# A change to a kernel

A Trainium2 kernel in Tile. Each change is traced through the code before it is run; then its result is given, and at the end why.

## The inputs

From the reference program:

~~~python
D_MODEL = 1024
BATCH = 1
SEQ = 256
DEPTH = 2
CHUNK = 64
Q_BLOCK = 128
N_A_LAYERS = DEPTH // 2
N_B_LAYERS = DEPTH - N_A_LAYERS
RWKV_HEAD = 64
RWKV_HEADS = D_MODEL // RWKV_HEAD
DECAY_LORA = 64
ICLR_LORA = 64
GATE_LORA = 160
LNX_EPS = 64e-5
MLA_HEADS = 16
QK_NOPE = 64
QK_ROPE = 32
V_HEAD = 64
Q_LORA = 384
KV_LORA = 256
ROPE_THETA = 10000.0
NEG_INF = -1e30
D_FF = 2816
CONV_W = 3
NORM_EPS = 1e-6
ROPE_THETA_2 = 500000.0
ROPE_FRACTION = 4
N_MIXERS = 2
DIFF_HEAD_DIM = 64
DIFF_HEADS = D_MODEL // (2 * DIFF_HEAD_DIM)
DIFF_V_DIM = 2 * DIFF_HEAD_DIM
DSA_HEAD_DIM = 64
DSA_HEADS = D_MODEL // DSA_HEAD_DIM
DSA_Q_RANK = D_MODEL // 4
IDX_HEADS = 8
IDX_DIM = 64
TOPK_MAX = 256
D_FF_2 = 4 * D_MODEL
N_DIFF_LAYERS = (DEPTH + 1) // 2
N_DSA_LAYERS = DEPTH // 2
_drawn_inputs = setup_inputs
def setup_inputs(seed=0):
    out = dict(first_inputs(seed))
    for name, value in second_inputs(seed + 1).items():
        if name != "x":
            out[name + "_2"] = value
    return out
def setup_inputs(seed=0):
    import zlib
    import numpy as np
    out = dict(_drawn_inputs(seed))
    spreads = {}
    factors = {'ffn_conv_b': 4.873,
     'a_w1': 6.473,
     'a_w2': 6.807,
     'norm_mix_2': 4.338,
     'norm_mlp_2': 3.507,
     'diff_q_norm_2': 8.0,
     'diff_k_norm_2': 8.0,
     'diff_lam_q1_2': 4.913,
     'diff_lam_k1_2': 8.0,
     'diff_subln_2': 5.899,
     'dsa_cq_norm_2': 7.153,
     'dsa_q_norm_2': 8.0,
     'dsa_k_norm_2': 8.0}
    for name, (base, spread) in spreads.items():
        noise = np.random.default_rng([zlib.crc32(name.encode()), seed]).standard_normal(out[name].shape)
        drawn = base * np.exp(spread * noise) if base else spread * noise
        out[name] = __import__('jax').numpy.asarray(drawn.astype(out[name].dtype))
    for name, factor in factors.items():
        out[name] = (out[name] * factor).astype(out[name].dtype)
    return out
~~~

## The kernel

This version passes the check below. Parts that the changes do not touch are left out, as marked.

~~~python
# ... lines 1 to 5 stand in the diff
from concourse import mybir
F32 = mybir.dt.float32
F32R = mybir.dt.float32r
I32 = mybir.dt.int32
AF = mybir.ActivationFunctionType
OP = mybir.AluOpType
AX = mybir.AxisListType
T = 256
D = 1024
F1 = 2816
F2 = 4096
EPS = 1e-6
SLOTS = 45
class Feeder:
    def __init__(self, k, plan, raw_ahead=8, split_ahead=6):
        self.k, self.plan = k, plan
        self.raw, self.parts = {}, {}
        self.n_dma = self.n_split = self.n_used = 0
        self.raw_ahead, self.split_ahead = raw_ahead, split_ahead
        self.cap = len(plan)
        self.lo_pool = False
    def prime(self):
        self._dma_to(self.raw_ahead)
    def _dma_to(self, n):
        k = self.k
        while self.n_dma < min(n, len(self.plan)):
            i = self.n_dma
            (nk, w), pieces = self.plan[i]
            t = k.slot([128, nk, w])
            for c0, c1, src in pieces:
                k.nc.sync.dma_start(t[:, :, c0:c1], src)
            self.raw[i] = t
            self.n_dma += 1
    def _split_to(self, n):
        k = self.k
        while self.n_split < min(n, len(self.plan)):
            i = self.n_split
            shape = [128, *self.plan[i][0]]
            self._dma_to(i + 1)
            raw = self.raw.pop(i)
            hi, lo = k.slot(shape, F32R), k.slot(shape, F32R)
            k.nc.scalar.activation(hi, raw, AF.Copy)
            (k.nc.gpsimd if self.lo_pool else k.nc.vector).tensor_tensor(lo, raw, hi, op=OP.subtract)
            self.parts[i] = (hi, lo)
            self.n_split += 1
            self._dma_to(i + 1 + self.raw_ahead)
    def get(self):
# ... lines 53 to 55 left out
        return self.parts.pop(i)
# ... lines 57 to 61 left out
def plan_b(w, rows, cols, width=512, rk=2):
    out = []
    for c0 in range(0, cols, width):
        for kt in range(0, rows // 128, rk):
            out.append(unit(w, kt * 128, min(rk, rows // 128 - kt), c0, width))
# ... lines 67 to 69 left out
class K:
    def __init__(self, ctx, tc):
# ... lines 72 to 78 left out
        self.bg = []
        self.stage = "s"
    def name(self, s):
        self.uid += 1
        return f"{self.stage}_{s}_{self.uid}"
    def slot(self, shape, dt=F32, tag="s4"):
        return self.slots.tile(shape, dt, name=self.name("slot"), tag=tag)
# ... lines 86 to 107 left out
    def sumsq(self, parts, n):
        nc = self.nc
        ss = self.sm(len(parts))
        for i, p in enumerate(parts):
# ... lines 112 to 139 left out
    def feat_tiles(self, nkt=8):
        g = (nkt + 3) // 4
        return ([self.slot([128, 4, T], F32R) for _ in range(g)],
                [self.slot([128, 4, T], F32R) for _ in range(g)])
# ... lines 144 to 148 left out
    def gemm_b(self, *args, **kw):
        for _ in self.gemm_b_steps(*args, **kw):
            pass
    def gemm_b_steps(self, nkt, widths, lhs, done, rk=2, tail=0, head=0, before_b1=None):
        W = self.W
        for h, width in enumerate(widths):
            ps = [self.acc()[:, :width], self.acc()[:, :width]]
            steps = [(k0, min(rk, nkt - k0)) for k0 in range(0, nkt, rk)]
            def mms(b, chunk, kt0, n):
                hi, lo = chunk
                for i in range(n):
                    kt = kt0 + i
                    lh, ll = lhs(kt, b)
                    self.mm3(ps[b], lh, ll, hi[:, i, :], lo[:, i, :], kt == 0, kt == nkt - 1)
                if kt0 + n == nkt:
                    done(h, b, ps[b])
            nh = min(head, len(steps)) if h == 0 else 0
            nt = min(tail, len(steps) - nh) if h == len(widths) - 1 else 0
            if nh:
                ch = []
                for s in steps[:nh]:
                    ch.append(W.get())
                    mms(0, ch[-1], *s)
                    yield
                if before_b1:
                    before_b1()
                for c, s in zip(ch, steps[:nh]):
                    mms(1, c, *s)
                    yield
                W.advance()
            elif h == 0 and before_b1:
                before_b1()
            for s in steps[nh:len(steps) - nt]:
                c = W.get()
                for b in (0, 1):
                    mms(b, c, *s)
                W.advance()
                yield
            if nt:
                ch = []
                for s in steps[len(steps) - nt:]:
                    ch.append(W.get())
                    mms(0, ch[-1], *s)
                    yield
                for c, s in zip(ch, steps[len(steps) - nt:]):
                    mms(1, c, *s)
                    yield
                W.advance()
    def tick(self, n=1):
        while n and self.bg:
            try:
                next(self.bg[0])
                n -= 1
            except StopIteration:
                self.bg.pop(0)
    def drain(self):
        while self.bg:
            self.tick()
    def weave(self, gens, every=1, n=1):
        gens, i = list(gens), 0
        while gens:
            for g in list(gens):
                try:
                    next(g)
                except StopIteration:
                    gens.remove(g)
            i += 1
            if i % every == 0:
                self.tick(n)
    def load_x(self, src):
        self.x = []
        for b in range(2):
            t = self.consts.tile([128, D], F32, name=f"x{b}")
            self.nc.scalar.dma_start(t, src[b * 128:(b + 1) * 128, :])
            self.x.append(t)
# ... lines 224 to 238 left out
    class PostNorm:
        def __init__(self, k, g):
            self.k, self.g = k, g
            self.ss = [k.sm(2, tag="pss", bufs=4) for _ in range(2)]
            self.t = [k.slot([128, D]) for _ in range(2)]
        def half(self, h, b, m):
            k = self.k
            k.sq_part(m, self.ss[b][:, h:h + 1], D)
            c = slice(h * 512, (h + 1) * 512)
            k.nc.vector.tensor_tensor(self.t[b][:, c], m, self.g[:, c], op=OP.mult)
            if h == 1:
                r = k.rstd(self.ss[b])
                for c in (slice(0, 512), slice(512, D)):
                    k.nc.vector.scalar_tensor_tensor(k.x[b][:, c], self.t[b][:, c], r, k.x[b][:, c],
                                                     op0=OP.mult, op1=OP.add)
    class Add:
        def __init__(self, k):
            self.k = k
        def half(self, h, b, m):
            c = slice(h * 512, (h + 1) * 512)
            self.k.nc.vector.tensor_tensor(self.k.x[b][:, c], m, self.k.x[b][:, c], op=OP.add)
    def load_rows_t(self, pieces, name):
        nc = self.nc
        n = sum(r for _, r in pieces)
# ... lines 263 to 272 left out
    def conv_consts(self, l):
        nf = F1 // 128
        rows = [(self.a["ffn_conv_w"][l, j].rearrange("(f p) -> f p", p=128), nf) for j in range(3)]
        rows.append((self.a["ffn_conv_b"][l].rearrange("(f p) -> f p", p=128), nf))
        return self.load_rows_t(rows, f"conv{l}").rearrange("p (j f) -> p j f", j=4)
    def hid_tiles(self, nf):
        n = (nf + 3) // 4
        return ([self.slot([128, 4, T], F32R) for _ in range(n)],
                [self.slot([128, 4, T], F32R) for _ in range(n)])
    def gemm_a(self, hi, lo, out):
        wt = [self.W.get() for _ in range(2)]
        for j in range(2):
            c = slice(j * 128, (j + 1) * 128)
            o = out[:, j * T:(j + 1) * T]
# ... lines 287 to 290 left out
    def conv_ffn_in(self, l, hi, lo, cw):
# ... lines 292 to 294 left out
        for p in range(nf // 2):
# ... lines 296 to 298 left out
            box = self.slot([128, 2, 512])
            gc, hd = box[:, 0], box[:, 1]
            for j in range(2):
                f = 2 * p + j
                o = j * T
                nc.scalar.activation(gc[:, o:o + T], pg[:, o:o + T], AF.Identity, scale=cw[:, 2, f:f + 1],
                                     bias=cw[:, 3, f:f + 1])
                for s in (1, 2):
                    nc.vector.scalar_tensor_tensor(gc[:, o + s:o + T], pg[:, o:o + T - s], cw[:, 2 - s, f:f + 1],
                                                   gc[:, o + s:o + T], op0=OP.mult, op1=OP.add)
# ... lines 309 to 318 left out
    def mlp_in(self, hi, lo):
# ... lines 320 to 322 left out
        for p in range(nf // 2):
            pu = self.acc()
            self.gemm_a(hi, lo, pu)
            box = self.slot([128, 2, 512])
            u, hd = box[:, 0], box[:, 1]
# ... lines 328 to 336 left out
    def hid_lhs(self, H):
        HH, HL = H
# ... lines 339 to 352 left out
    def ffn(self, l, tail=4):
# ... lines 354 to 360 left out
        H = self.conv_ffn_in(l, hi, lo, cw)
        pn = self.PostNorm(self, g3)
        ps = {}
        self.gemm_b(F1 // 128, [512, 512], self.hid_lhs(H), pn.half, tail=tail)
    def mlp(self, i, tail=4):
# ... lines 366 to 370 left out
        H = self.mlp_in(hi, lo)
        self.gemm_b(F2 // 128, [512, 512], self.hid_lhs(H), self.Add(self).half, tail=tail)
    def rope_setup(self):
# ... lines 374 to 381 left out
        box = self.slot([128, 8, 48])
        ang, n, r, inv = (box[:, i].rearrange("p (b f) -> p b f", b=2) for i in range(4))
        pos = box[:, 4, :4].rearrange("p (k b) -> p k b", k=2)
# ... lines 385 to 463 left out
    def attend(self, b, score, V, scale, sel, OH, OL):
# ... lines 465 to 478 left out
        def part2(pr, e):
# ... lines 480 to 484 left out
            if pr[0] % 8 == 5:
                g = pr[0] // 8
                pv = po[g].rearrange("p (k t) -> p k t", k=4)
                h = OH[g][:, :, b * 128:(b + 1) * 128]
                nc.scalar.activation(h, pv, AF.Copy)
                nc.vector.tensor_tensor(OL[g][:, :, b * 128:(b + 1) * 128], pv, h, op=OP.subtract)
        return self.lagged(pairs, part1, part2)
    @staticmethod
    def lagged(items, part1, part2, lag=2):
        st = []
        for it in items:
            st.append((it, part1(it)))
# ... lines 497 to 500 left out
    def feat_lhs(self, H, L):
        return lambda kt, b: (H[kt // 4][:, kt % 4, b * 128:(b + 1) * 128],
                              L[kt // 4][:, kt % 4, b * 128:(b + 1) * 128])
    def plan_mla(self):
        A = self.a
# ... lines 506 to 508 left out
    def mla(self):
# ... lines 510 to 532 left out
        def lat_norm(b, ps, n, g, nk, hi, lo):
# ... lines 534 to 537 left out
            later.append(lambda: self.transpose_split(c, hi, lo, b, range(nk)))
# ... lines 539 to 546 left out
        self.gemm_b(8, [288], self.feat_lhs(KH, KL), kv_done, rk=3)
        self.gemm_b(8, [384], self.feat_lhs(QH, QL), q_done)
        for f in later:
            f()
        V = [self.slot([128, D]) for _ in range(2)]
        KF = [[self.slot([128, 8, 96]) for _ in range(2)] for _ in range(2)]
        QF = [[self.slot([128, 8, 96]) for _ in range(2)] for _ in range(2)]
        KT = [self.slot([128, 4, T]) for _ in range(4)]
        QT = [self.slot([128, 4, T]) for _ in range(4)]
# ... lines 556 to 566 left out
        def up_done(h, b, ps):
# ... lines 568 to 573 left out
            later.append(lambda: to_feature(KF, KT, h, b))
        self.gemm_b(2, [512] * 4, self.feat_lhs(CH, CL), up_done)
        def qu_done(h, b, ps):
# ... lines 577 to 580 left out
            later.append(lambda: to_feature(QF, QT, h, b))
            later.pop(0)()
        self.gemm_b(3, [384] * 4, self.feat_lhs(DH, DL), qu_done)
        for f in later:
            f()
        OH, OL = self.feat_tiles()
# ... lines 587 to 589 left out
        for b in range(2):
            self.attend(b, score, lambda kb, hd: V[kb][:, hd * 64:hd * 64 + 64], 96.0 ** -0.5, None, OH, OL)
        pn = self.PostNorm(self, self.bcast(A["norm_g"][1, 1], D))
        self.gemm_b(8, [512, 512], self.feat_lhs(OH, OL), pn.half, tail=2)
    class QK:
        def __init__(self, k, g):
# ... lines 596 to 611 left out
            self.T = [k.slot([128, 4, T]) for _ in range(2)]
# ... lines 613 to 627 left out
        def flip(self, h, b):
# ... lines 629 to 633 left out
            o = self.T[h][:, :, b * 128:(b + 1) * 128]
# ... lines 635 to 639 left out
        def head(self, hd, lo, hi):
            return self.T[hd // 8][(hd % 2) * 64:(hd % 2) * 64 + 64, hd // 2 % 4, lo:hi]
    def plan_diff(self):
        return plan_b(self.a["diff_w_in_2"][0], D, 3 * D) + plan_b(self.a["diff_w_out_2"][0], D, D)
    def diff(self):
# ... lines 645 to 667 left out
        V = [self.slot([128, D]) for _ in range(2)]
        def done(h, b, ps):
# ... lines 670 to 675 left out
        self.gemm_b(8, [512] * 6, self.feat_lhs(hi, lo), done)
        OH, OL = self.feat_tiles()
        for b in range(2):
# ... lines 679 to 681 left out
            def part1(j):
                es, rs = [], []
                for c in range(2):
                    ps = self.tp()
                    for i in range(2):
                        hd = 2 * (2 * j + i) + c
                        nc.tensor.matmul(ps[:, i * 256:i * 256 + nk], Q.head(hd, b * 128, b * 128 + 128),
                                         Kk.head(hd, 0, nk), start=True, stop=True)
# ... lines 690 to 692 left out
                    es.append(e)
                    rs.append(r)
# ... lines 695 to 700 left out
            def part2(j, a):
# ... lines 702 to 708 left out
                if j % 2 == 1:
# ... lines 710 to 717 left out
                    for i in range(4):
                        c = slice(i * 128, i * 128 + 128)
# ... lines 720 to 723 left out
            for q in range(2):
                self.transpose_split(so[q], OH[q:q + 1], OL[q:q + 1], b, range(4))
        self.gemm_b(8, [512, 512], self.feat_lhs(OH, OL), self.Add(self).half, tail=2)
    def plan_dsa(self):
        w = self.a["dsa_w_in_2"][0]
        out = []
        for kt in range(0, 8, 2):
            r = w[kt * 128:(kt + 2) * 128].rearrange("(k p) n -> p k n", p=128)
            out.append(((2, 328), [(0, 256, r[:, :, :256]), (256, 328, r[:, :, 2304:2376])]))
# ... lines 733 to 735 left out
    def dsa(self):
# ... lines 737 to 746 left out
        V = [self.slot([128, D]) for _ in range(2)]
        IQ = self.slot([128, 4, T])
        IK = self.slot([128, 2, 2, T])[:, 0]
        wi = [self.sm(8, tag="w_idx", bufs=2) for _ in range(2)]
# ... lines 751 to 753 left out
        def first(h, b, ps):
# ... lines 755 to 771 left out
            later.append(flip)
        self.gemm_b(8, [328], self.feat_lhs(hi, lo), first)
# ... lines 774 to 777 left out
        self.gemm_b(8, [512, 512], self.feat_lhs(hi, lo), k_done)
# ... lines 779 to 787 left out
        self.gemm_b(2, [512], self.feat_lhs(CH, CL), iq_done)
# ... lines 789 to 792 left out
        self.gemm_b(2, [512, 512], self.feat_lhs(CH, CL), q_done)
# ... lines 794 to 799 left out
        for b in range(2):
            nk = 128 * (b + 1)
            box = self.slot([128, 4, 256])
            sc, wk, md = box[:, 0, :nk], box[:, 1, :nk], box[:, 2, :nk]
            for j, (i, s) in enumerate(((0, 0), (0, 1), (1, 0), (1, 1))):
                ps = self.tp()
                rows = slice(64 * s, 64 * s + 64)
# ... lines 807 to 821 left out
            for rnd in range(8):
                nc.vector.max(m8, cur)
                nc.vector.match_replace(wk, m8, cur, -3.2e38)
                cur = wk
            nc.vector.tensor_scalar(md, wk, -3.2e38, -1e30, op0=OP.not_equal, op1=OP.mult)
            sel.append(md)
# ... lines 828 to 832 left out
        self.gemm_b(8, [512, 512], self.feat_lhs(hi, lo), v_done)
        OH, OL = self.feat_tiles()
        def score(hd, b, o, nk):
            nc.tensor.matmul(o, Q.head(hd, b * 128, b * 128 + 128), Kk.head(hd, 0, nk), start=True, stop=True)
        for b in range(2):
            self.attend(b, score, lambda kb, hd: V[kb][:, hd * 64:hd * 64 + 64], 0.125, sel[b], OH, OL)
        self.gemm_b(8, [512, 512], self.feat_lhs(OH, OL), self.Add(self).half, tail=2)
# ... lines 840 to 844 left out
    def rwkv_consts(self):
# ... lines 846 to 849 left out
        self.S0 = [self.slot([128, 2, 4, 128])[:, 0] for _ in range(1)]
        box = self.slot([128, 8, 128])
        self.S0.append(box[:, :4, :])
        for t in self.S0:
            nc.gpsimd.memset(t, 0.0)
        t = box[:, 4]
# ... lines 856 to 859 left out
        f = box[:, 5].rearrange("p (b n) -> p b n", b=2)
# ... lines 861 to 864 left out
        m = box[:, 6:8].rearrange("p a (m n) -> p (a m) n", m=2)
# ... lines 866 to 869 left out
        m = cp.tile([128, 32], F32, name="tri32")
        for q in range(4):
            p = slice(32 * q, 32 * q + 32)
            nc.vector.tensor_scalar(m[p], jp[p, p], 0.0, None, op0=OP.is_gt)
        self.tri32 = m
        pi = cp.tile([128, 1], I32, name="part_i")
        nc.gpsimd.iota(pi, pattern=[[1, 1]], base=0, channel_multiplier=1)
        nc.vector.tensor_scalar(pi, pi, 16, None, op0=OP.bitwise_and)
        eo = cp.tile([128, 2], F32, name="even_odd")
        nc.vector.tensor_copy(eo[:, 1:2], pi)
        nc.vector.tensor_scalar(eo[:, 1:2], eo[:, 1:2], 1.0 / 16.0, None, op0=OP.mult)
        nc.vector.tensor_scalar(eo[:, 0:1], eo[:, 1:2], -1.0, 1.0, op0=OP.mult, op1=OP.add)
        self.even, self.odd = eo[:, 0:1], eo[:, 1:2]
    def rwkv(self):
        nc, W, A = self.nc, self.W, self.a
        g0 = self.bcast(A["norm_g"][0, 0], D)
        mu = self.load_rows_t([(A["a_mu"][0].rearrange("i (k p) -> (i k) p", p=128), 48)], "mu")
        mu = mu.rearrange("p (i k) -> p i k", i=6)
        ahead = W.raw_ahead, W.split_ahead
        W.raw_ahead, W.split_ahead = 5, 3
        W.lo_pool = True
        W.prime()
        w1 = self.slot([128, 8, 128])
        nc.sync.dma_start(w1[:, :, :64], A["a_w1"][0].rearrange("(k p) n -> p k n", p=128))
        nc.sync.dma_start(w1[:, :, 64:], A["a_a1"][0].rearrange("(k p) n -> p k n", p=128))
        lora2 = {}
        for n in ("w", "a"):
            t = self.slot([128, D])
            nc.sync.dma_start(t[:64], A[f"a_{n}2"][0])
            nc.sync.dma_start(t[64:65], A[f"a_{n}0"])
            lora2[n] = t
        self.rwkv_consts()
        hf = [self.slot([128, 4, T]) for _ in range(2)]
        for b in range(2):
            h = self.pre_norm(b, g0)
            for g in range(2):
                p = self.tp()
                for i in range(4):
                    kt = 4 * g + i
                    nc.tensor.transpose(p[:, i * 128:(i + 1) * 128], h[:, kt * 128:(kt + 1) * 128], self.ident)
                nc.scalar.activation(hf[g][:, :, b * 128:(b + 1) * 128], p.rearrange("p (k t) -> p k t", k=4),
                                     AF.Copy)
        xx = [self.slot([128, 4, T]) for _ in range(2)]
# ... lines 913 to 920 stand in the diff
                                               op0=OP.mult, op1=OP.add)
            return t
        def split(t):
            hi = [self.slot([128, 4, T], F32R) for _ in range(2)]
            lo = [self.slot([128, 4, T], F32R) for _ in range(2)]
            for g in range(2):
                nc.scalar.activation(hi[g], t[g], AF.Copy)
                nc.vector.tensor_tensor(lo[g], t[g], hi[g], op=OP.subtract)
            return hi, lo
        raw = {}
        def project(n, parts):
# ... lines 932 to 938 stand in the diff
                p = self.tp()
                for kt in range(8):
                    nc.tensor.matmul(p[:64, :T], w1[:, kt, 64 * i:64 * i + 64], x[kt // 4][:, kt % 4], start=kt == 0,
                                     stop=kt == 7)
                    if kt % 4 == 3:
                        yield
                nc.scalar.activation(hid[:64, i], p[:64, :T], AF.Copy if i else AF.Tanh)
            nc.vector.memset(hid[64:65, 0:2], 1.0)
        def gate_in(hid):
            g1 = [self.slot([128, 4, 160]) for _ in range(2)]
            for j in range(2):
                nc.sync.dma_start(g1[j], A["a_g1"][0, 512 * j:512 * (j + 1)].rearrange("(k p) n -> p k n", p=128))
            xg = shifted(5)
            yield
            pg = self.tp()
            for c0, c1 in ((0, 128), (128, 160)):
                o = pg[:c1 - c0, :T] if c0 == 0 else pg[:c1 - c0, T:]
                for kt in range(8):
                    nc.tensor.matmul(o, g1[kt // 4][:, kt % 4, c0:c1], xg[kt // 4][:, kt % 4], start=kt == 0,
                                     stop=kt == 7)
                    if kt % 4 == 3:
                        yield
            nc.scalar.activation(hid[:, 2], pg[:, :T], AF.Sigmoid)
# ... lines 962 to 979 stand in the diff
        nc.sync.dma_start(g2a, A["a_g2"][0, :128])
        nc.sync.dma_start(g2b[:32], A["a_g2"][0, 128:])
        self.rope_setup()
        OH, OL = self.feat_tiles()
# ... lines 984 to 1000 stand in the diff
        for i, n in enumerate(names):
            v = self.a[n].rearrange("a h n -> a (h n)") if n == "a_r_k" else self.a[n]
            v = v[0, 512 * H:512 * (H + 1)]
            self.nc.sync.dma_start(t[:, i], bass.AP(tensor=v.tensor, offset=v.offset, ap=[[0, 128], [1, 512]]))
        return [t[:, i:i + 1, :].to_broadcast([128, 2, 512]) for i in range(len(names))]
    def rwkv_decay(self, H, E, hid, lora2):
        nc = self.nc
        cols = slice(512 * H, 512 * (H + 1))
        sl = lambda: self.slot([128, 2, 512])
        SG, AA = sl(), sl()
        for i, (n, t) in enumerate((("w", SG), ("a", AA))):
            for b in range(2):
                p = self.acc()
                nc.tensor.matmul(p, hid[:65, i, b * 128:(b + 1) * 128], lora2[n][:65, cols], start=True, stop=True)
                nc.scalar.activation(t[:, b], p, AF.Sigmoid)
                yield
        EP, EN, EA = sl(), sl(), sl()
        for b in range(2):
            p = self.acc()
            nc.tensor.matmul(p, self.cum_m, SG[:, b], start=True, stop=True)
            nc.vector.scalar_tensor_tensor(EA[:, b], SG[:, b], self.dec_c, p, op0=OP.mult, op1=OP.add)
            nc.scalar.activation(EP[:, b], p, AF.Exp)
            nc.scalar.activation(EN[:, b], p, AF.Exp, scale=-1.0)
            yield
        nc.scalar.activation(EA, EA, AF.Exp)
        pf = self.tp()
        for ft in range(4):
            for b in range(2):
                nc.tensor.matmul(pf[:, ft * 64:(ft + 1) * 64], SG[:, b, ft * 128:(ft + 1) * 128], self.f_cols[:, b],
                                 start=b == 0, stop=b == 1)
        f = self.sm(4, tag="f4", bufs=2)
        nc.scalar.activation(f, pf[:, :256].rearrange("p (f n) -> p f n", f=4)[:, :, 0], AF.Exp)
        E.update(SG=SG, AA=AA, EP=EP, EN=EN, EA=EA, f=f)
    def rwkv_keys(self, H, E, raw):
        nc = self.nc
        k_k, k_a = self.rwkv_vecs(H, "a_k_k", "a_k_a")
        heads = lambda t: t.rearrange("p b (h n) -> p (b h) n", h=8)
        K_, AA, EN, EA, SQ = raw["k"][H], E["AA"], E["EN"], E["EA"], E["SG"]
        KK, t1 = self.slot([128, 2, 512]), self.slot([128, 2, 512])
        nc.vector.tensor_tensor(KK, K_, k_k, op=OP.mult)
        nc.scalar.activation(SQ, KK, AF.Square)
        nc.vector.scalar_tensor_tensor(t1, AA, -1.0, k_a, op0=OP.add, op1=OP.mult)
        nc.vector.tensor_tensor(AA, AA, EN, op=OP.mult)
        yield
        ss, rn = self.sm(16), self.sm(16)
        nc.vector.tensor_reduce(ss, heads(SQ), axis=AX.X, op=OP.add)
        nc.gpsimd.tensor_scalar(rn, ss, 1e-24, None, op0=OP.max)
        nc.gpsimd.tensor_tensor(rn, rn, self.mhalf, op=OP.pow)
        yield
        nc.vector.scalar_tensor_tensor(K_, t1, 1.0, K_, op0=OP.add, op1=OP.mult)
        nc.vector.tensor_tensor(EN, K_, EN, op=OP.mult)
        yield
        nc.vector.tensor_tensor(heads(KK), heads(KK), self.over_cols(rn, 64), op=OP.mult)
        nc.vector.scalar_tensor_tensor(EA, KK, -1.0, EA, op0=OP.mult, op1=OP.mult)
        nc.vector.tensor_tensor(AA, KK, AA, op=OP.mult)
        yield
        F = []
        for t in (EA, AA, EN):
            F.append(self.feat_major(t))
            yield
        E.update(F=F, B=AA, Kt=EN)
    def feat_major(self, src):
        nc = self.nc
        t = self.slot([128, 4, T])
        for b in range(2):
            p = self.tp()
            for ft in range(4):
                nc.tensor.transpose(p[:, ft * 128:(ft + 1) * 128], src[:, b, ft * 128:(ft + 1) * 128], self.ident)
            nc.scalar.activation(t[:, :, b * 128:(b + 1) * 128], p.rearrange("p (f t) -> p f t", f=4), AF.Copy)
        return t
    @staticmethod
    def hb(b, hd):
        return (hd % 2) * 8 + b * 4 + hd // 2
    def rwkv_base_init(self):
        nc = self.nc
        self.Y32 = self.slot([128, 2, 512])
# ... lines 1077 to 1094 stand in the diff
            rows = slice(sub * 64, sub * 64 + 64)
            for b in range(2):
                for ft in range(4):
                    o = (b * 4 + ft) * 32
                    for i in range(4):
                        s = slice(32 * i, 32 * i + 32)
                        c = slice(128 * b + 32 * i, 128 * b + 32 * i + 32)
                        nc.tensor.matmul(p[s, o:o + 32], F[1][rows, ft, c], F[0][rows, ft, c], start=True, stop=True)
            nc.vector.tensor_tensor(M32[:, sub * 8:sub * 8 + 8], p[:, :256].rearrange("p (h c) -> p h c", h=8),
                                    self.over_heads(self.tri32, 8), op=OP.mult)
            yield
        Dv = Dt[:, :, :16].rearrange("p j h -> p h j")
# ... lines 1107 to 1115 stand in the diff
            lv = L[:, r, :, :r].rearrange("p k (o m) -> p k o m", o=1).to_broadcast([128, 2, r, r])
            xv = X16[:, :r, :, :r].rearrange("p c k m -> p k c m")
            nc.vector.tensor_tensor(pv, lv, xv, op=OP.mult)
            nc.vector.tensor_reduce(X16[:, :r, :, r].rearrange("p c k -> p k c"), pv, axis=AX.X, op=OP.add)
# ... lines 1120 to 1141 stand in the diff
        nc.vector.scalar_tensor_tensor(Y32[:, :, 16:], yh, self.odd, pz[:, :256].rearrange("p (h c) -> p h c", h=16),
                                       op0=OP.mult, op1=OP.add)
        E["Y32"] = Y32
    def rwkv_scores(self, E, b, rhs, kind):
        nc = self.nc
        F = E["F"]
        tok = slice(128 * b, 128 * b + 128)
        S = {}
        st = [self.slot([128, 2, 4, 128]) for _ in range(2)]
        for t in st:
            nc.gpsimd.memset(t[64:, :, :, :64], 0.0)
        tri = self.tri64[:, 2 * kind:2 * kind + 1]
        for q, (sub, f0) in enumerate(((0, 0), (1, 0), (0, 2), (1, 2))):
            s = st[q // 2][:, q % 2]
            rows = slice(sub * 64, sub * 64 + 64)
            p = self.tp()
            for j in range(2):
                ft = f0 + j
                for m in range(2):
                    o = (2 * j + m) * 128
                    nc.tensor.matmul(p[:, o:o + 128], F[m + 1][rows, ft, tok], rhs(ft, rows),
                                     start=True, stop=True)
                    S[2 * ft + sub, m] = s[:, 2 * j + m]
            pv = p.rearrange("p (m t) -> p m t", m=4)
            nc.scalar.activation(s[:64, :, 64:], pv[:64, :, 64:], AF.Copy)
            nc.vector.tensor_tensor(s[:64, :, :64], pv[:64, :, :64], tri[:64].to_broadcast([64, 4, 64]), op=OP.mult)
            nc.vector.tensor_tensor(s[64:, :, 64:], pv[64:, :, 64:], tri[64:].to_broadcast([64, 4, 64]), op=OP.mult)
            yield
        return S
    def rwkv_solve(self, H, b, E, V):
        nc = self.nc
        F = E["F"]
        tok = slice(128 * b, 128 * b + 128)
        M = yield from self.rwkv_scores(E, b, lambda ft, rows: F[0][rows, ft, tok], 0)
        pr, pu = self.acc(), self.tp()
        for hd in range(8):
            c = slice(hd * 64, hd * 64 + 64)
            nc.tensor.matmul(pr[:, c], M[hd, 1], V[:, b, c], start=hd == 0, stop=False, skip_group_check=True)
        if b:
            for ft in range(4):
                c = slice(ft * 128, ft * 128 + 128)
                nc.tensor.matmul(pr[:, c], F[0][:, ft, tok], E["S0"][:, ft], start=False, stop=False,
                                 skip_group_check=True)
        RU = self.slot([128, 2, 512])
        Rs, U = RU[:, 0], RU[:, 1]
        for i in range(4):
            s = slice(32 * i, 32 * i + 32)
            if i:
                for hd in range(8):
                    c = slice(hd * 64, hd * 64 + 64)
# ... lines 1192 to 1194 left out
            yield
            for hd in range(8):
                c = slice(hd * 64, hd * 64 + 64)
                nc.tensor.matmul(pu[s, c], E["Y32"][s, self.hb(b, hd), :], Rs[s, c], start=True, stop=True)
            nc.vector.tensor_copy(U[s], pu[s])
            yield
        E["U", b] = U
        if b == 0:
            pS = self.tp()
            for ft in range(4):
                c = slice(ft * 128, ft * 128 + 128)
                nc.tensor.matmul(pS[:, c], E["Kt"][:, 0, c], V[:, 0, c], start=True, stop=False)
                nc.tensor.matmul(pS[:, c], E["B"][:, 0, c], U[:, c], start=False, stop=True)
            pv = pS.rearrange("p (f v) -> p f v", f=4)
            S0 = E["S0"] = self.S0[H]
            for sub in range(2):
                r = slice(sub * 64, sub * 64 + 64)
                nc.vector.tensor_tensor(S0[r, :, r], pv[r, :, r],
                                        E["f"][r].rearrange("p (f o) -> p f o", o=1).to_broadcast([64, 4, 64]),
                                        op=OP.mult)
    def rwkv_query(self, H, E, raw, hid, g2):
        nc = self.nc
        cols = slice(512 * H, 512 * (H + 1))
        r_k, lnx_w = self.rwkv_vecs(H, "a_r_k", "a_lnx_w")
        lnx_b, = self.rwkv_vecs(H, "a_lnx_b")
        heads = lambda t: t.rearrange("p b (h n) -> p (b h) n", h=8)
        R, V, EP = raw["r"][H], raw["v"][H], E["EP"]
        nc.vector.tensor_tensor(EP, R, EP, op=OP.mult)
        yield
        E["RT"] = self.feat_major(EP)
        yield
        rk = self.slot([128, 2, 512])
        nc.gpsimd.tensor_tensor(rk, E["Kt"], r_k, op=OP.mult)
        nc.vector.tensor_tensor(rk, EP, rk, op=OP.mult)
        bon = self.sm(16)
        nc.vector.tensor_reduce(bon, heads(rk), axis=AX.X, op=OP.add)
        T2, G = self.slot([128, 2, 512]), self.slot([128, 2, 512])
        for b in range(2):
            p = self.acc()
            nc.tensor.matmul(p, hid[:, 2, b * 128:(b + 1) * 128], g2[0][:, cols], start=True, stop=False)
            nc.tensor.matmul(p, hid[:32, 3, b * 128:(b + 1) * 128], g2[1][:32, cols], start=False, stop=True)
            nc.scalar.activation(G[:, b], p, AF.Copy)
            yield
        nc.gpsimd.tensor_tensor(heads(T2), heads(V), self.over_cols(bon, 64), op=OP.mult)
        nc.gpsimd.tensor_tensor(T2, T2, lnx_b, op=OP.add)
        nc.gpsimd.tensor_tensor(T2, T2, G, op=OP.mult)
        nc.gpsimd.tensor_tensor(G, G, lnx_w, op=OP.mult)
        E.update(T2=T2, G=G)
    def rwkv_out(self, H, b, E, V, OH, OL):
        nc = self.nc
        U, RT = E["U", b], E["RT"]
        Aq = yield from self.rwkv_scores(E, b, lambda ft, rows: RT[rows, ft, b * 128:(b + 1) * 128], 1)
        py = self.acc()
# ... lines 1248 to 1253 stand in the diff
                c = slice(ft * 128, ft * 128 + 128)
                nc.tensor.matmul(py[:, c], RT[:, ft, b * 128:(b + 1) * 128], E["S0"][:, ft], start=False, stop=True,
                                 skip_group_check=True)
        yield
        hv = lambda t: t.rearrange("p (h n) -> p h n", h=8)
        sl = self.slot([128, 2, 512])
        yc, sq = sl[:, 0], sl[:, 1]
        m, v, r = self.sm(8), self.sm(8), self.sm(8)
        nc.vector.tensor_reduce(m, hv(py), axis=AX.X, op=OP.add)
        nc.vector.tensor_scalar(m, m, 1.0 / 64.0, None, op0=OP.mult)
        nc.vector.tensor_tensor(hv(yc), hv(py), self.over_cols(m, 64), op=OP.subtract)
        nc.scalar.activation(sq, yc, AF.Square, scale=0.125)
        yield
        nc.vector.tensor_reduce(v, hv(sq), axis=AX.X, op=OP.add)
        nc.gpsimd.tensor_scalar(v, v, 64e-5, None, op0=OP.add)
        nc.gpsimd.tensor_tensor(r, v, self.mhalf[:, :8], op=OP.pow)
        nc.vector.tensor_tensor(yc, yc, E["G"][:, b], op=OP.mult)
        nc.vector.tensor_tensor(hv(yc), hv(yc), self.over_cols(r, 64), op=OP.mult)
        nc.vector.tensor_tensor(yc, yc, E["T2"][:, b], op=OP.add)
        self.transpose_split(yc, [OH], [OL], b, range(4))
STAGES = ["rwkv", "ffn0", "mla", "ffn1", "diff", "mlp0", "dsa", "mlp1"]
def tile_kernel(tc, names, aps, stages=tuple(STAGES)):
    with ExitStack() as ctx:
        k = K(ctx, tc)
        k.a = dict(zip(names, aps))
        out = aps[len(names)]
        x = k.a["x"].rearrange("b t d -> (b t) d")
        o = out.rearrange("b t d -> (b t) d")
        plans = {"rwkv": lambda: k.plan_rwkv(), "mla": lambda: k.plan_mla(), "diff": lambda: k.plan_diff(),
                 "dsa": lambda: k.plan_dsa(), "ffn0": lambda: k.plan_ffn(0), "ffn1": lambda: k.plan_ffn(1),
                 "mlp0": lambda: k.plan_mlp(0), "mlp1": lambda: k.plan_mlp(1)}
        runs = {"rwkv": lambda: k.rwkv(), "mla": lambda: k.mla(), "diff": lambda: k.diff(),
                "dsa": lambda: k.dsa(), "ffn0": lambda: k.ffn(0), "ffn1": lambda: k.ffn(1),
                "mlp0": lambda: k.mlp(0), "mlp1": lambda: k.mlp(1)}
        plan = []
        for s in stages:
            plan += plans[s]()
        k.load_x(x)
        k.W = Feeder(k, plan)
        k.setup()
        for s in stages:
            k.stage = s
# ... lines 1296 to 1306 left out
def kernel(**inputs):
    import numpy as _np
    import concourse.bacc as _bacc
    import concourse.tile as _tile
    from concourse import mybir as _mybir
    from concourse.bass_utils import run_bass_kernel_spmd as _run
    nc = _bacc.Bacc("TRN2", target_bir_lowering=False, num_devices=1)
    arrays, args = {}, []
    for name in _INS:
        a = _np.ascontiguousarray(inputs[name])
        arrays[f"in_{name}_dram"] = a
        args.append(nc.dram_tensor(f"in_{name}_dram", a.shape, _mybir.dt.from_np(a.dtype), kind="ExternalInput").ap())
    for i, (shape, dtype) in enumerate(_OUTS):
        dt = _mybir.dt.from_np(_np.dtype(dtype))
        args.append(nc.dram_tensor(f"out_{i}_dram", shape, dt, kind="ExternalOutput").ap())
# ... lines 1322 to 1326 left out
~~~

## The check

Each version is built for the chip and then run in the instruction-level simulator with its race detector on. The run must end, and the outputs must be finite and agree with the reference within bounds. A version can fail by a data race, a semaphore race, a deadlock, NaN or inf, wrong values, a read of memory that it has not written, or a refusal by the build. The simulator fills memory that was never written with NaN and refuses most reads of bytes that still belong to an earlier tile. Tile gives a tile its slot at its first write; tiles of one tag take their slots in the order in which the code first writes them, while other ready work may be reordered; a deadlock over slots is found when the kernel is built.

## Change 1, to the kernel above

~~~diff
--- before.py
+++ after.py
@@ -1,5 +1,6 @@
 import math
 from contextlib import ExitStack
+from itertools import islice
 import numpy as np
 import concourse.bass as bass
 import concourse.tile as tile
@@ -913,8 +914,8 @@
         for g in range(2):
             nc.vector.tensor_tensor(xx[g][:, :, 1:], hf[g][:, :, :T - 1], hf[g][:, :, 1:], op=OP.subtract)
             nc.vector.tensor_scalar(xx[g][:, :, 0:1], hf[g][:, :, 0:1], -1.0, None, op0=OP.mult)
-        def shifted(i):
-            t = [self.slot([128, 4, T]) for _ in range(2)]
+        def shifted(i, t=None):
+            t = t or [self.slot([128, 4, T]) for _ in range(2)]
             for kt in range(8):
                 g, q = divmod(kt, 4)
                 nc.vector.scalar_tensor_tensor(t[g][:, q], xx[g][:, q], mu[:, i, kt:kt + 1], hf[g][:, q],
@@ -932,7 +933,7 @@
             raw[n] = [self.slot([128, 2, 512]) for _ in range(2)]
             def done(h, b, ps):
                 nc.scalar.activation(raw[n][h][:, b], ps, AF.Copy)
-            self.bg.append(self.gemm_b_steps(8, [512, 512], self.feat_lhs(*parts), done))
+            return self.gemm_b_steps(8, [512, 512], self.feat_lhs(*parts), done)
         def lora_in(hid):
             for i, n in ((0, 3), (1, 4)):
                 x = shifted(n)
@@ -962,18 +963,20 @@
             nc.scalar.activation(hid[:32, 3], pg[:32, T:], AF.Sigmoid)
         hid = self.slot([128, 4, T])
         E = [{}, {}]
-        project("k", split(shifted(1)))
+        self.bg.append(project("k", split(shifted(1))))
         self.weave([lora_in(hid)])
+        self.bg.append(gate_in(hid))
         self.weave([self.rwkv_decay(H, E[H], hid, lora2) for H in range(2)])
         xv = split(shifted(2))
         self.drain()
-        project("v", xv)
+        self.bg.append(project("v", xv))
         self.weave([self.rwkv_keys(H, E[H], raw) for H in range(2)])
-        self.bg.append(gate_in(hid))
+        def last():
+            shifted(0, xx)
+            yield from project("r", split(xx))
+        self.bg.append(last())
         self.rwkv_base_init()
         self.weave([self.rwkv_base(H, E[H]) for H in range(2)])
-        self.drain()
-        project("r", split(shifted(0)))
         self.weave([self.rwkv_solve(H, 0, E[H], raw["v"][H]) for H in range(2)])
         self.drain()
         g2a, g2b = self.slot([128, D]), self.slot([128, D])
@@ -984,17 +987,14 @@
         def first_out(H):
             yield from self.rwkv_query(H, E[H], raw, hid, (g2a, g2b))
             yield from self.rwkv_out(H, 0, E[H], raw["v"][H], OH[H], OL[H])
-        self.w_o_ticks = 0
         self.weave([self.rwkv_solve(H, 1, E[H], raw["v"][H]) for H in range(2)] + [first_out(H) for H in range(2)])
         W.raw_ahead, W.split_ahead = ahead
         W.lo_pool = False
         pn = self.PostNorm(self, self.bcast(A["norm_g"][0, 1], D))
-        self.bg.append(self.gemm_b_steps(8, [512, 512], self.feat_lhs(OH, OL), pn.half, head=4, tail=2))
-        for H in range(2):
-            for _ in self.rwkv_out(H, 1, E[H], raw["v"][H], OH[H], OL[H]):
-                if len(self.bg) and self.w_o_ticks < 4:
-                    self.tick()
-                    self.w_o_ticks += 1
+        w_o = self.gemm_b_steps(8, [512, 512], self.feat_lhs(OH, OL), pn.half, head=4, tail=2)
+        self.bg.append(islice(w_o, 4))
+        self.weave([self.rwkv_out(H, 1, E[H], raw["v"][H], OH[H], OL[H]) for H in range(2)])
+        self.bg.append(w_o)
         self.drain()
     def rwkv_vecs(self, H, *names):
         t = self.slot([128, 2, 512])
@@ -1077,18 +1077,18 @@
         self.base_t = []
         for H in range(2):
             box = [self.slot([128, 2, 16, 32]) for _ in range(2)]
-            Dt, Moff, P1z = box[0][:, 0], box[0][:, 1], box[1][:, 0]
-            X16 = box[1][:, 1].rearrange("p c (k r) -> p c k r", k=2)
-            for t in (Dt, Moff, P1z, X16):
+            Dt, Moff = box[0][:, 0], box[0][:, 1]
+            X16 = box[1][:, 0].rearrange("p c (k r) -> p c k r", k=2)
+            for t in (Dt, Moff, X16):
                 nc.gpsimd.memset(t, 0.0)
             for r in range(16):
                 nc.gpsimd.memset(X16[:, r, :, r:r + 1], 1.0)
-            self.base_t.append((Dt, Moff, P1z, X16))
+            self.base_t.append((Dt, Moff, X16, box[1][:, 1].rearrange("p a b -> p (a b)")))
     def rwkv_base(self, H, E):
         nc = self.nc
         F = E["F"]
-        Dt, Moff, P1z, X16 = self.base_t[H]
-        wk, Xc = self.slot([128, 2, 512]), self.slot([128, 2, 512])
+        Dt, Moff, X16, Lf = self.base_t[H]
+        Xc = self.slot([128, 2, 512])
         M32, Y32 = (t.rearrange("p (h c) -> p h c", h=16) for t in (Xc[:, 0], self.Y32[:, H]))
         for sub in range(2):
             p = self.tp()
@@ -1107,9 +1107,9 @@
         nc.vector.tensor_scalar(Dv, M32[:, :, :16], self.even, None, op0=OP.mult)
         nc.vector.scalar_tensor_tensor(Dv, M32[:, :, 16:], self.odd, Dv, op0=OP.mult, op1=OP.add)
         nc.vector.tensor_scalar(Moff[:, :, 16:], M32[:, :, 16:], self.even, None, op0=OP.mult)
-        L = wk[:, 0].rearrange("p (t k s) -> p t k s", t=16, k=2)
-        nc.vector.transpose(wk[:, 0], Dt.rearrange("p a b -> p (a b)"))
-        prod = wk[:, 1, :2 * 15 * 15].rearrange("p (k n) -> p k n", k=2)
+        L = Lf.rearrange("p (t k s) -> p t k s", t=16, k=2)
+        nc.vector.transpose(Lf, Dt.rearrange("p a b -> p (a b)"))
+        prod = Xc[:, 1, :2 * 15 * 15].rearrange("p (k n) -> p k n", k=2)
         nc.vector.tensor_copy(X16[:, 0, :, 1], L[:, 1, :, 0])
         for r in range(2, 16):
             pv = prod[:, :, :r * r].rearrange("p k (c m) -> p k c m", c=r)
@@ -1120,22 +1120,22 @@
             if r % 2:
                 yield
         Xv, Yc = (Xc[:, i].rearrange("p (c h) -> p c h", c=16) for i in range(2))
-        nc.vector.tensor_copy(wk[:, 0].rearrange("p (r k c) -> p r k c", r=16, k=2), X16.rearrange("p c k r -> p r k c"))
+        nc.vector.tensor_copy(Lf.rearrange("p (r k c) -> p r k c", r=16, k=2), X16.rearrange("p c k r -> p r k c"))
         nc.vector.transpose(Xc[:, 0], X16.rearrange("p a b c -> p (a b c)"))
-        nc.vector.transpose(Xc[:, 1], wk[:, 0])
+        nc.vector.transpose(Xc[:, 1], Lf)
         yield
         p1 = self.tp()
         for h in range(16):
             for i in range(4):
                 s = slice(32 * i, 32 * i + 32)
                 nc.tensor.matmul(p1[s, h * 16:(h + 1) * 16], Moff[s, h, :], Xv[s, :, h], start=True, stop=True)
-        nc.vector.tensor_copy(P1z[:, :, :16], p1[:, :256].rearrange("p (h c) -> p h c", h=16))
+        nc.vector.tensor_copy(Dt[:, :, :16], p1[:, :256].rearrange("p (h c) -> p h c", h=16))
         yield
         pz = self.tp()
         for h in range(16):
             for i in range(4):
                 s = slice(32 * i, 32 * i + 32)
-                nc.tensor.matmul(pz[s, h * 16:(h + 1) * 16], P1z[s, h, :], Yc[s, :, h], start=True, stop=True)
+                nc.tensor.matmul(pz[s, h * 16:(h + 1) * 16], Dt[s, h, :], Yc[s, :, h], start=True, stop=True)
         yield
         yh = Yc[:, :, :16].rearrange("p c h -> p h c")
         nc.vector.tensor_scalar(Y32[:, :, :16], yh, self.even, None, op0=OP.mult)
@@ -1248,6 +1248,8 @@
         for hd in range(8):
             c = slice(hd * 64, hd * 64 + 64)
             nc.tensor.matmul(py[:, c], Aq[hd, 1], V[:, b, c], start=hd == 0, stop=False, skip_group_check=True)
+        for hd in range(8):
+            c = slice(hd * 64, hd * 64 + 64)
             nc.tensor.matmul(py[:, c], Aq[hd, 0], U[:, c], start=False, stop=not b, skip_group_check=True)
         if b:
             for ft in range(4):
~~~

### Trace

**1. The hunks.**
- Import of `islice`.
- `shifted(i, t=None)` may write into a given pair of tiles.
- `project` returns the generator instead of queueing it.
- `gate_in` is queued before the decay weave. `last()` replaces the drained `project("r", ...)` and writes into `xx`.
- W_o: `islice(w_o, 4)` goes in the background, the two `rwkv_out(H, 1, ...)` are woven, then `w_o` is queued again.
- Base: `P1z` and `wk` are dropped. `Lf` is `box[1][:, 1]`, `prod` moves to `Xc[:, 1]`, and `Dt[:, :, :16]` takes the p1 result.
- `rwkv_out`: one loop over `hd` becomes two, on bank `py`.

**2. `shifted(0, xx)`.** The call is `scalar_tensor_tensor(t[g][:, q], xx[g][:, q], mu, hf[g][:, q])`, so out equals in0 exactly, with no shifted overlap. Does anyone still need `xx`? Its readers are shifted(1), (3), (4), (2) and (5). Shifted(5) sits in `gate_in`, queued behind k. `self.drain()` before `project("v", xv)` finishes it, and `last` is appended later. The old difference is dead by then. `t = t or [...]` sees a non-empty list, and `split(xx)` reads the updated tiles.

**3. Names in `raw`.** `raw["k"]` is set at the first `project` and drained before keys. `raw["v"]` is set before keys. `raw["r"]` appears only when `last` first advances. It is read in `rwkv_query`, after the drain that follows solve 0. The queue is FIFO, so v is complete before `last` starts.

**4. Ticks.** k has 8 yields. The lora weave gives 5 ticks (4 yields plus the ending trip). Decay gives 7: three go to k, and in the fourth k stops and `gate_in` makes its first step; three more follow, then the drain. v has 8 yields and the keys weave gives 8 ticks, so all v matmuls are traced. Base has 2 + 7 + 3 = 12 yields, hence 13 ticks; `last` needs 9 calls and finishes inside base.

**5. `gate_in` beside decay.** It writes `hid[:, 2]` and `hid[:32, 3]`; decay reads `hid[:65, 0..1]`. These are disjoint. `pg` is held over yields. Its second group starts only after the first has all 8 kt, so the start that clears bits in quadrant 0 harms no open sum. Decay's `pf` is another tile, written and read with no yield between. Readers of `hid[:, 2]` come much later, in query.

**6. Slots, taking 45 of one size.** With `raw_ahead` 5 and `split_ahead` 3, the feeder holds about 5 + 6, plus 2 for the chunk in use. Lines 53 to 61 are left out, so this is an estimate.
- After decay: S0 2, hid 1, hf 2, xx 2, raw k 2, decay 10, g1 and xg 4, feeder 11 = 34. `shifted(2)` and its split add at most 5, giving 39.
- Keys (as before the change): 7 + raw k 2 + 10 + xv 4 + raw v 2 + feeder 13 + vecs 2 + KK/t1 4 = 44.
- Base: 7 + raw v 2 + EP, AA, EN and F for two halves 12 + Y32 1 + boxes 4 + Xc 2 = 28, with feeder 11 = 39. In `last`, hf dies and xx dies as the four split tiles come, leaving 39. Raw r 2 and the current chunk 2 give 43.

The base phase stays below the keys phase, which the change leaves alone.

**7. Final weave slots.** S0 2, V 2, OH/OL 4, U 2, F[1], F[2] 4, RT 2, T2/G 4 = 20. Two halves of `st` add 4, and PostNorm `t[0]` 1, perhaps the broadcast 1: 26. Four held chunks are 8 and raw 8 with the restored lookahead: 42. `sl` comes after `st` has its last read, so they do not add. This is nearer the limit than before by 2, but under it. Scratch in `sq_part` is in unseen lines.

**8. `Lf` and `Dt`.** `Lf` is not memset. Is it read before being written? `nc.vector.transpose(Lf, Dt...)` writes all 16·32 = 512 columns first. `X16` is `box[1][:, 0]`, so the copy from `X16` to `Lf` touches different halves, and L's last reader is the r = 15 product, earlier on VectorE. Tile draws the dependencies.

`Dt`: the memset zeros all of it, and `Dv` writes columns :16 only, so 16: stays zero as in `P1z`. Its reader, the transpose into `Lf`, precedes `tensor_copy(Dt[:, :, :16], p1...)`. The pz matmul then sees exactly `P1z`'s content.

**9. `prod` in `Xc[:, 1]`.** Size 2·225 = 450 of 512. M32 is `Xc[:, 0]`, another half. At r = 2, `pv` uses 4 columns per k; at r = 15, 225. Each is written by `tensor_tensor` before the reduce. `transpose(Xc[:, 1], Lf)` comes after the last reduce, and `Yc` reads only that result.

**10. `islice(w_o, 4)`.** `rk=2`, `nkt=8` gives 4 steps and `nh` = 4. The four items are mms(0, ...) on steps 0 to 3, reading OH/OL columns 0:128, written by `first_out`. A fifth `next` on the islice raises without advancing `w_o`. The weave has 7 trips, so the slice empties. Columns 128:256 are read only after `bg.append(w_o)`, behind both `transpose_split` calls.

**11. PSUM in that weave.** Two `py` plus `ps[0]` are 3 acc tiles; `ps[1]` is first written afterwards. In code order the earlier weave has two `pr` and two `py` open in its ninth trip, so four acc banks are likely. Scores' tp tiles do not cross yields.

**12. `py` order.** The start at hd = 0 clears the bank's bits on all quadrants. hd 1 to 7 of the V loop find clear bits in their own 64 columns and overwrite; the U loop then adds. The Trainium skill's PSUM page gives this rule: only the first matmul in a bank clears, and later groups on disjoint columns overwrite. The `if b` part still adds last, so the sums are equal.

**13. Weighing.** No data fault is found. The riskiest new access is the reuse of `Dt` as the pz operand, closed by the full memset and by `Dv` touching only `:16`. The residual risk is a slot deadlock in the final weave through unseen feeder or PostNorm scratch. The forecast is a pass.

Verdict before the run: it passes the check (chance of passing: 85 in 100).

### Result

The version passed the check.

## Why change 1 passed

A near version read memory that it had not written, or went out of bounds:

~~~text
RuntimeError: Attempt to read data for sbuf tensor rwkv_slot_253_1804 (id: 202) accessed memory that's potentially conflicting with
  - rwkv_slot_152_680 (line 85, 
~~~

From that version to this one:

~~~diff
--- before.py
+++ after.py
@@ -1,4 +1,5 @@
 import math
 from contextlib import ExitStack
+from itertools import islice
 import numpy as np
 import concourse.bass as bass
@@ -991,6 +992,8 @@
         W.lo_pool = False
         pn = self.PostNorm(self, self.bcast(A["norm_g"][0, 1], D))
-        self.bg.append(self.gemm_b_steps(8, [512, 512], self.feat_lhs(OH, OL), pn.half, head=4, tail=2, before_b1=lambda: None))
+        w_o = self.gemm_b_steps(8, [512, 512], self.feat_lhs(OH, OL), pn.half, head=4, tail=2)
+        self.bg.append(islice(w_o, 4))
         self.weave([self.rwkv_out(H, 1, E[H], raw["v"][H], OH[H], OL[H]) for H in range(2)])
+        self.bg.append(w_o)
         self.drain()
     def rwkv_vecs(self, H, *names):
~~~

The easiest place to break is the W_o matmul beside the woven `rwkv_out(H, 1, ...)`. Each of those generators has 6 yields (4 in `rwkv_scores`, one after the matmuls into `py`, one after `sq`), so its closing `transpose_split(yc, [OH], [OL], b, range(4))`, which fills columns 128:256, runs in trip 7. With `head=4` the first four steps of `w_o` call `mms(0, ...)` and read only columns 0:128, filled by `first_out`. The fifth calls `mms(1, ...)` and reads columns 128:256. `self.bg.append(islice(w_o, 4))` stops the background work at four steps, and `self.bg.append(w_o)` resumes it after the weave.

The near version queued the whole generator with `before_b1=lambda: None`, which holds nothing back. Its ticks in trips 5 and 6 read block 1 for kt 0 to 3, all in `OH[0]`/`OL[0]`, before the code writes them. Tile can order a read only after writes already traced, so those bytes still held an older tile. The message says this of `rwkv_slot_253_1804` against `rwkv_slot_152_680`; that the former is `OH[0]` or `OL[0]` is likely, not named. The rule comes from the code's trace order and the message. The kernel before the change was protected by `self.w_o_ticks < 4`.

On a chip. No chip run of this version is shown, and a pass in the simulator leaves that open.

The trace in hindsight. Step 10 decided it: four items, 7 trips, and block 1 read only after both `transpose_split` calls; the recount agrees. Step 13 ranked the reuse of `Dt` as riskiest; step 8 closes that soundly, but the near version broke at step 10's place.

The tick counts (5, 7, 8, 13) and slot sums (34, 39, 44, 43, 42) recount as stated. Steps 6 and 7 rest on the left-out feeder lines, so step 7's 42 is an estimate. Step 11's four acc banks are inferred from code order, not printed. The pass settles both doubts for this build: no deadlock over slots or banks.

To carry over. When a background generator is woven with the producers of its operand, count its steps against the trip in which each operand block is written, and find the line that stops it before the first unwritten block.
